# A change to a kernel

A Trainium2 kernel in raw Bass. Each change is traced through the code before it is run; then its result is given, and at the end why.

## The inputs

From the reference program:

~~~python
D_MODEL = 1024
BATCH = 1
SEQ = 512
DEPTH = 1
CHUNK = 64
Q_BLOCK = 128
HEAD_DIM = 64
N_DIFF_HEADS = 4
N_SB_HEADS = 8
DIFF_WIDTH = N_DIFF_HEADS * 2 * HEAD_DIM
SB_WIDTH = N_SB_HEADS * HEAD_DIM
MIX_WIDTH = DIFF_WIDTH + SB_WIDTH
IN_WIDTH = 3 * MIX_WIDTH
D_FF = 4 * D_MODEL
ROPE_THETA = 10000.0
NORM_EPS = 1e-6
N_MOD = 6
DEPTH_2 = 2
N_MIXERS = 2
EXPAND = 2
D_INNER = EXPAND * D_MODEL
CONV_WIDTH = 31
CONV_IN_PROJ = 3 * D_INNER
RET_HEADS = 4
RET_QK_DIM = D_MODEL // RET_HEADS
RET_V_DIM = D_INNER // RET_HEADS
RET_IN_PROJ = 2 * RET_HEADS * RET_QK_DIM + 2 * D_INNER
CHUNK_2 = 128
ROPE_BASE = 10000.0
EPS = 1e-6
N_CONV_LAYERS = (DEPTH_2 + 1) // 2
N_RET_LAYERS = DEPTH_2 // 2
_first_inputs = second_inputs
_narrow_inputs = second_inputs
M_HEADS = 8
M_DQK = 64
M_DV = 128
M_QK = M_HEADS * M_DQK
M_V = M_HEADS * M_DV
M_CONV = 4
S_HEADDIM = 64
S_INNER = D_MODEL
S_HEADS = S_INNER // S_HEADDIM
S_GROUPS = 4
S_STATE = 128
S_CONV = 4
D_FF_3 = 2752
FFN_CONV = 3
def setup_inputs(seed=0):
    out = dict(first_inputs(seed))
    for name, value in second_inputs(seed + 1).items():
        if name != "x":
            out[name + "_2"] = value
    for name, value in third_inputs(seed + 2).items():
        if name != "x":
            out[name + "_3"] = value
    return out
def setup_inputs(seed=0):
    import zlib
    import numpy as np
    out = dict(_drawn_inputs(seed))
    spreads = {}
    factors = {'mix_norm_g': 3.235, 'lambda_q1': 5.858, 'lambda_k2': 8.0, 'diff_subln_g': 4.43}
    for name, (base, spread) in spreads.items():
        noise = np.random.default_rng([zlib.crc32(name.encode()), seed]).standard_normal(out[name].shape)
        drawn = base * np.exp(spread * noise) if base else spread * noise
        out[name] = __import__('jax').numpy.asarray(drawn.astype(out[name].dtype))
    for name, factor in factors.items():
        out[name] = (out[name] * factor).astype(out[name].dtype)
    return out
~~~

## The kernel

This version passes the check below. Parts that the changes do not touch are left out, as marked.

~~~python
import math
from contextlib import ExitStack, contextmanager
import concourse.bass as bass
import numpy as np
from concourse import mybir
F32 = mybir.dt.float32
F32R = mybir.dt.float32r
I32 = mybir.dt.int32
ALU = mybir.AluOpType
ACT = mybir.ActivationFunctionType
AX_X = mybir.AxisListType.X
ds = bass.ds
# ... lines 13 to 15 left out
D = 1024
KC = D // P
TW = 256
# ... lines 19 to 22 left out
D_INNER = 2048
CONV_K = 31
RET_HEADS = 4
M_HEADS, M_CONV = 8, 4
GATE_ROWS = 32
S_HEADS, S_GROUPS, S_CONV = 16, 4, 4
FFN3, FFN3_K = 2752, 3
LAMBDA_INIT = 0.8 - 0.6 * math.exp(0.0)
ALPHA = 2.0 ** 0.25
CONST_SQ = ["ident", "ones", "rot", "diff_mask", "strict", "strict_neg", "neg_upper", "neg_ones", "causal_neg"]
EXP_AND_LOG = "natural_log_exp_and_others"
def constants():
# ... lines 35 to 44 left out
    sq = {
# ... lines 46 to 58 left out
    rope = np.stack([np.cos(ang.astype(np.float64)), np.sin(ang.astype(np.float64))], 1).astype(f)
# ... lines 60 to 82 left out
def col(st, name, c, rows=P):
# ... lines 84 to 86 left out
def sems(nc, ctx, prefix, names):
    taken = {s.num for s in FINISHED}
    made = []
# ... lines 90 to 99 left out
        self.ctx, self.programs, self.inner = ctx, {}, []
# ... lines 101 to 113 left out
    part = Part(ctx)
# ... lines 115 to 122 left out
    part.follow = follow
    return part
def zeroing(steps, passed=None):
    part = Part(ExitStack())
# ... lines 127 to 139 left out
def apart(nc, name, *parts):
    steps = []
    for n, part in enumerate(parts):
        before = meeting(nc, f"{name}{n}")
        for engine in ("sync", "gpsimd"):
            if engine in part.programs:
                before.programs[engine] = before.follow
        steps += [before, part]
    return steps + [meeting(nc, f"{name}_end")]
# ... lines 149 to 155 left out
        for part in parts:
# ... lines 157 to 160 left out
    for part in parts:
# ... lines 162 to 165 left out
def load_parts(nc, st, t):
# ... lines 167 to 174 left out
    moves, r, st.col0 = [], 0, {}
# ... lines 176 to 178 left out
        st.col0[name] = r
# ... lines 180 to 214 left out
    part, beside_weights, columns, lam_part = (Part(c) for c in (ctx, *(ExitStack() for _ in range(3))))
    part.c_act = c_act
    part.first_turned = turned, 1
# ... lines 218 to 221 left out
    def _(act):
# ... lines 223 to 230 left out
        for c in range(KC):
            act.wait_ge(xt_turned, c + 1)
            act.activation(st.X[:, c, :], st.PS[:, c % 4, :], ACT.Copy).then_inc(x_out, 1)
# ... lines 234 to 238 left out
    def _(act):
# ... lines 240 to 245 left out
        act.dma_start(st.skip_row[:, :], t["s_d_3"].to_broadcast([P, S_HEADS])).then_inc(heads_in, 16)
# ... lines 247 to 278 left out
    def _(act):
        act.wait_ge(turned, 2)
        act.activation(st.params[:, P:5 * P], st.PS[:, 4, :], ACT.Copy)
        act.activation(st.params[:, 5 * P:n_rows], st.PS[:, 5, 0:tail_rows], ACT.Copy).then_inc(params_out, 1)
# ... lines 283 to 305 left out
    part.eps_in = params_out, 1
    return part, small_loads, beside_weights, columns, lam_part
def modulation_parts(nc, st, t, c_act, first_turned, norm_sum):
    ctx = ExitStack()
    SLOT = lambda s: st.raw_slot(s) if s < 2 else LATER_SLOT(s - 2)
    LATER_SLOT = lambda s: st.spare[:, 4 * s:4 * s + 4, :].rearrange("p c (h n) -> p (c h) n", h=2)
# ... lines 312 to 320 left out
    sums = st.A[:, 24:24 + len(by_dve), :].rearrange("p c (h n) -> p (c h) n", h=2)
# ... lines 322 to 324 left out
    part, credits, rest, later_v = (Part(c) for c in (ctx, *(ExitStack() for _ in range(3))))
# ... lines 326 to 434 left out
    part.second_slot_free = second_slot_free
    first_slot_read = free[0], rounds + 1 + later // N
    return credits, part, rest, load_later, later_v, later_pe, later_end, first_slot_read
def last_modulation_parts(nc, st, t, name, memory_free):
    ctx = ExitStack()
# ... lines 440 to 446 stand in the diff
    column = lambda n, b: st.PS[:, 7, 2 * (first + n) + b:2 * (first + n) + b + 1]
    w = t["ada_w"][0].rearrange("(k p) n -> p k n", p=P)
    def load(sp):
        sp.wait_ge(*memory_free)
        for n in range(N):
            sp.dma_start(SLOT(n), w[:, :, ds((first + n) * TW, TW)]).then_inc(landed[n], 16)
    def add_up(dve, n):
        dve.wait_ge(landed[n], 16)
        for k in range(KC):
            a = odd if k % 2 else sums[:, n, :]
            if k < 2:
                dve.tensor_scalar(a, SLOT(n)[:, k, :], silu_c[:, k:k + 1], None, ALU.mult)
            else:
                dve.scalar_tensor_tensor(a, SLOT(n)[:, k, :], silu_c[:, k:k + 1], a, ALU.mult, ALU.add)
            if k % 2:
                dve.drain()
        dve.tensor_tensor(sums[:, n, :], sums[:, n, :], odd, ALU.add)
# ... lines 464 to 470 left out
    part = Part(ctx)
# ... lines 472 to 479 left out
def norm_part(nc, st, name, src, width, eps, gain, shift=None, out=None, split=None, centre=False,
# ... lines 481 to 486 left out
    hi_in, lo_in = sems(nc, ctx, name, "hi lo") if split else [None, None]
    scratch = st.spare[:, 0:6, :] if scratch is None else scratch
    mean, rstd = (scratch[:, k, :] for k in (4, 5))
    NSQ = 4
    TOTAL, SUMSQ = (st.PS[:, k, :] for k in banks)
    sq = scratch[:, 0:NSQ, :]
    y = out or tmp or src
    shift_after = bool(shift and out and not silu)
    part = Part(ctx)
    part.out_ready = lambda c: (scaled, c + 1)
    part.ready = lambda k: (lo_in, k + 1)
    @part.tensor
    def _(pe):
# ... lines 500 to 506 left out
        for c in range(n):
            pe.wait_ge(squared, c + 1)
            pe.matmul(SUMSQ, st.ones, sq[:, c % NSQ, :], start=(c == 0), stop=(c == n - 1)).then_inc(added, 1)
    @part.scalar
    def _(act):
        act.drain()
        for c in range(n):
# ... lines 514 to 519 left out
            act.activation(sq[:, c % NSQ, :], src[c], ACT.Square).then_inc(squared, 1)
# ... lines 521 to 523 left out
        act.activation(rstd, sq[:, 0, :], ACT.Exp, scale=-0.5).then_inc(rstd_in, 1)
        def hi(c):
# ... lines 526 to 529 left out
            else:
                act.activation(split[0][c], y[c], ACT.Copy).then_inc(hi_in, 1)
# ... lines 532 to 543 left out
    def _(dve):
# ... lines 545 to 553 left out
        def lo(c):
            dve.wait_ge(hi_in, c + 1)
            dve.scalar_tensor_tensor(split[1][c], y[c], shift[c] if b_folded else 0.0,
                                     split[0][c].bitcast(F32), ALU.add, ALU.subtract).then_inc(lo_in, 1)
# ... lines 558 to 568 left out
def first_norm_parts(nc, st, src, eps, gain, shift, hi, lo, scratch, eps_in):
    ctx = ExitStack()
    squared, added, rstd_in, scaled, hi_in, lo_in = sems(nc, ctx, "n1", "squared added rstd scaled hi lo")
    sums, apply = Part(ctx), Part(ExitStack())
# ... lines 573 to 595 left out
    def _(dve):
        def low(c):
            dve.wait_ge(hi_in, c + 1)
            dve.scalar_tensor_tensor(lo[c], y[c % 2], shift[c], hi[c].bitcast(F32),
                                     ALU.add, ALU.subtract).then_inc(lo_in, 1)
# ... lines 601 to 609 left out
class EarlyNorm:
    def __init__(self, nc, st, name, src_seg, eps, gain, split, shift=None, inner=None, scratch=19):
        self.nc, self.st, self.src, self.eps, self.gain, self.split = nc, st, src_seg, eps, gain, split
        self.shift, self.inner = shift, inner
        self.ctx = ExitStack()
        (self.raw_hi, self.raw_lo, self.squared, self.added, self.total, self.rstd_in, self.made, self.hi_in,
         self.lo_in) = sems(
            nc, self.ctx, name, "raw_hi raw_lo squared added total rstd made hi lo")
        self.shift_total, self.last_total = (1, 2) if shift else (None, 1)
        self.first_made = KC + 1
        if inner:
            self.mixed, self.gained, self.rescaled = sems(nc, self.ctx, name, "mixed gained rescaled")
        A = st.A
# ... lines 623 to 625 left out
        self.acc = [A[:, scratch + k, :] for k in range(n)]
        self.sq = [[A[:, scratch + 2 + 2 * k + j, :] for j in range(2)] for k in range(n)]
        self.wide = A[:, scratch + 6, :]
        self.first = A[:, scratch + 7:scratch + 9, :]
        self.sums = [st.PS[:, 6 + k, :] for k in range(n)]
        self.rstd = st.PS[:, 6, :]
        self.scales = [1.0] if not inner else [None, 1.0]
        src_seg.after = self.after_tile
        self.part = Part(self.ctx)
        self.part.scalar(self.scalar)
        self.part.vector(self.vector)
    def ready(self, k):
# ... lines 638 to 644 left out
    def scalar(self, act):
        st, X = self.st, self.st.X
# ... lines 647 to 656 left out
        def raw(c):
            act.activation(self.RH[c], X[:, c, :], ACT.Copy, scale=self.gain[c]).then_inc(self.raw_hi, 1)
# ... lines 659 to 674 left out
        act.activation(self.rstd, self.acc[0], ACT.Exp, scale=-0.5).then_inc(self.rstd_in, 1)
        act.activation(self.wide, self.acc[0], ACT.Exp, scale=-0.5).then_inc(self.rstd_in, 1)
        if self.inner:
            act.activation(self.inner[2], self.acc[1], ACT.Exp, scale=-0.5).then_inc(self.rstd_in, 1)
        for c in range(8):
            act.wait_ge(self.made, c + 1)
# ... lines 681 to 683 left out
            else:
                act.activation(self.split[0][c], y, ACT.Copy).then_inc(self.hi_in, 1)
        for c in range(8 * bool(self.inner)):
            act.activation(X[:, c, :], X[:, c, :], ACT.Copy, scale=self.inner[3][c]).then_inc(self.gained, 1)
# ... lines 688 to 703 left out
        st, X = self.st, self.st.X
# ... lines 705 to 745 left out
    def take(self, dve, acc, freed):
        st = self.st
        dve.wait_ge(self.rstd_in, 2)
        wide = self.wide.rearrange("p (o n) -> p o n", o=1).to_broadcast([P, 2, S])
        dve.tensor_tensor(self.first, acc, wide, ALU.mult)
        dve.drain().then_inc(freed, 1)
        if self.shift:
            dve.wait_ge(self.total, self.shift_total)
            v = st.vec_sum
            dve.tensor_copy(v[:, 0:4], st.PS[:, 7, 0:4])
            dve.drain()
            parts = v[:, 0:4].rearrange("p (b n) -> p b n", n=2)
            dve.tensor_tensor(v[:, 4:6], parts[:, :, 0], parts[:, :, 1], ALU.add)
            dve.drain()
            for b in range(2):
                dve.tensor_scalar(self.first[:, b, :], self.first[:, b, :], v[:, 4 + b:5 + b], None, ALU.add)
        dve.drain().then_inc(self.made, 1)
        return self.first
class CentredNorm:
    EARLY, HALF = 6, 2
    def __init__(self, nc, st, name, src_seg, eps, gain, bias, split=None, pre=None, scratch=None):
        self.st, self.src, self.gain, self.bias, self.split, self.pre = st, src_seg, gain, bias, split, pre
# ... lines 768 to 778 left out
        spare = lambda k: scratch[:, k, :]
        bank = lambda k: st.PS[:, k, :]
        self.acc, self.rest, self.rest_sq = spare(0), spare(1), spare(2)
        self.sq = [spare(k) for k in ((3, 4, 5, 6, 12, 13, 14, 15) if pre else range(3, 11))]
# ... lines 783 to 787 left out
        src_seg.after = self.after_tile
# ... lines 789 to 791 left out
        self.part = Part(self.ctx)
# ... lines 793 to 799 left out
    def ready(self, k):
# ... lines 801 to 827 left out
        pe.matmul(self.SUMSQ, self.st.ones, self.sq[c], start=(c == 0 and not self.pre),
                  stop=(c == KC - 1)).then_inc(self.summed, 1)
# ... lines 830 to 849 left out
        st, X = self.st, self.st.X
# ... lines 851 to 866 left out
        act.activation(self.pivot, self.TOTAL, ACT.Copy, scale=1.0 / (self.EARLY * P)).then_inc(self.pivot_in, 1)
# ... lines 868 to 879 left out
        act.activation(self.sq[0], self.square_mean, ACT.Ln, bias=st.eps_col(self.eps))
        act.drain()
        act.activation(self.rstd, self.sq[0], ACT.Exp, scale=-0.5).then_inc(self.rstd_in, 1)
# ... lines 883 to 935 left out
def split_part(nc, st, name, src, hi, lo):
    ctx = ExitStack()
    made, hi_in, lo_in = sems(nc, ctx, name, "made hi lo")
    part = Part(ctx)
    part.ready = lambda k: (lo_in, k + 1)
# ... lines 941 to 954 left out
        self.col0, self.act, self.dve, self.more, self.act_more = col0, act, dve, more, act_more
        self.halves = halves
        self.order = order or ("act+dve" if act and dve else "dve" if dve else "act")
        self.takes = takes
        self.stages = self.order in ("act+dve", "dve+act", "gate")
class Seg:
    def __init__(self, w, rhs, rounds, phases, stride=2 * TW, mode="features", row0=0, rows=D, width=TW, ready=None, pieces=None):
        self.w, self.rhs, self.rounds, self.phases, self.mode = w, rhs, rounds, phases, mode
        self.row0, self.rows, self.stride, self.width, self.ready = row0, rows, stride, width, ready
        self.k_order, self.pieces = None, pieces
# ... lines 965 to 967 left out
        self.among = self.own_banks = self.ahead = False
        self.wide, self.amid_wide = mode == "wide", {}
        self.take_bank = None
        self.kept_busy = 0
        self.chunk0 = 0
        for p, ph in enumerate(phases):
# ... lines 974 to 996 left out
    def all_staged(self):
# ... lines 998 to 1000 left out
def tiles(w, rhs, n, col0, act=None, dve=None, **more):
    order, halves = more.pop("order", None), more.pop("halves", None)
    if n == 1:
        s = Seg(w, rhs, 1, [Phase(col0, act, dve, order)], **more)
    else:
        s = Seg(w, rhs, n // 2, [Phase(col0 + p * TW, act, dve, order, halves=halves) for p in range(2)], **more)
    return s
# ... lines 1008 to 1011 left out
def seg_tiles(eng, seg, peel=False):
# ... lines 1013 to 1036 left out
def weights_part(st, ctx, weight_sems, steps):
    landed, freed = weight_sems[0:2], weight_sems[2:4]
    split_done, multiplied, staged, posted, taken, asked, made, rounded, pair_split, bank_done = weight_sems[4:]
# ... lines 1040 to 1062 left out
        before = sum((g.base + q) % 2 == slot for q in range(p))
# ... lines 1064 to 1081 left out
        acc = acc_of(slot if g.own_banks else 0)
# ... lines 1083 to 1095 left out
        ph = g.phases[p]
# ... lines 1097 to 1110 left out
    part = Part(ctx)
    part.inner = [g for g in steps if isinstance(g, Part)]
    @part.sync
    def _(sp):
        def seg(g):
# ... lines 1116 to 1139 left out
    def _(dve):
        def seg(g):
# ... lines 1142 to 1173 left out
    def _(pool):
        pool.nop().then_inc(split_done, SLOTS)
        pool.nop().then_inc(multiplied, SLOTS)
        def seg(g):
# ... lines 1178 to 1203 left out
    def _(pe):
# ... lines 1205 to 1222 left out
        def seg(g):
# ... lines 1224 to 1229 left out
            for t, turn, slot, i, p in seg_tiles(pe, g):
# ... lines 1231 to 1242 left out
                if g.mode == "tokens":
                    order = [(k, rows, b, m) for b, m in blocks for k, rows in parts]
                else:
                    order = [(k, rows, b, m) for k, rows in parts for b, m in blocks]
                for k, rows, b, m in order:
# ... lines 1248 to 1257 left out
                    elif g.ready and b == 0:
                        pe.wait_ge(*g.ready(k))
# ... lines 1260 to 1273 left out
    def _(act):
        for s in range(SLOTS):
            act.nop().then_inc(freed[s], 1)
        def round_stage(g, ph, i, p):
            act.wait_ge(made, g.made_at(i, p))
            act.activation(ph.halves[0][:, ds(i * 4 + (2 * p + g.chunk0), 2), :], st.stage[:, g.stage_of(p), :, :],
                           ACT.Copy).then_inc(rounded, 1)
        def wide(g):
            order = wide_order(g)
# ... lines 1283 to 1293 left out
        def seg(g):
# ... lines 1295 to 1298 left out
            for t, turn, slot, i, p in seg_tiles(act, g):
# ... lines 1300 to 1312 left out
                if early:
                    act.wait_ge(g.early.made, g.early.first_made)
# ... lines 1315 to 1328 left out
def to_chunks(st, c0, func=ACT.Copy, scale=1.0, step=4):
# ... lines 1330 to 1344 left out
def add_to_x(st, gate=None, x_scale=1.0):
# ... lines 1346 to 1357 left out
def rope_parts(nc, st, t, tables_free, groups=((0, 4, 1), (5, 2, 6), (3, 7))):
    ctx = ExitStack()
    tables_in, rotated, by_sin, done = sems(nc, ctx, "rope", "tables_in rotated by_sin done")
# ... lines 1361 to 1367 left out
    def _(sp):
        sp.wait_ge(*tables_free)
        sp.dma_start(st.spare[:, 0:2, :], t["rope"]).then_inc(tables_in, 16)
    def group(chunks_of):
        part = Part(ExitStack())
        @part.tensor
        def _(pe):
            for c in chunks_of:
# ... lines 1376 to 1378 left out
                pe.matmul(ROTATED(c), st.sq["rot"], st.A[:, c, :], start=True, stop=True).then_inc(rotated, 1)
# ... lines 1380 to 1392 left out
def attention_part(nc, st, rope_done, hi, lo):
# ... lines 1394 to 1396 left out
    z_in, logged, sp_in, joined, suffixed, a_in, pv_done, pair_out, opened, hi_in, lo_in = sems(
# ... lines 1398 to 1414 left out
        i = b if i is None else i
        return a[:, START[b] + (i - b) * P:START[b] + (NB - b) * P]
    SPLIT = (4, 0, 5, 1, 6, 2, 7, 3)
# ... lines 1418 to 1423 stand in the diff
    def _(pe):
        def scores(n):
            h, qb = divmod(n, NB)
# ... lines 1427 to 1532 left out
    def _(act):
# ... lines 1534 to 1559 left out
        def copy_pair(c):
            act.wait_ge(pv_done, 2 * c + 2)
            act.activation(st.A[:, 12 + c, :], S_OUT, ACT.Copy).then_inc(pair_out, 1)
# ... lines 1563 to 1571 left out
        def copy_wt(n):
            act.wait_ge(turned, n + 1)
            w = (n % NB + 1) * P
            act.activation(WT(n)[:, 0:w], TURNED[:, 0:w], ACT.Copy).then_inc(wt_copied, 1)
# ... lines 1576 to 1587 left out
        def high(c):
            if c < DH:
                act.wait_ge(head_out, c + 1)
            act.activation(hi[c], RESULT[c], ACT.Copy).then_inc(hi_in, 1)
# ... lines 1592 to 1620 left out
    def _(dve):
# ... lines 1622 to 1664 left out
        def low(c):
            dve.wait_ge(hi_in, SPLIT.index(c) + 1)
            dve.tensor_tensor(lo[c], RESULT[c], hi[c].bitcast(F32), ALU.subtract).then_inc(lo_in, 1)
# ... lines 1668 to 1722 left out
        for part in TWO_PI:
# ... lines 1724 to 1746 left out
def retention_part(nc, st, t):
# ... lines 1748 to 1755 left out
    part, release = Part(ctx), Part(ExitStack())
# ... lines 1757 to 1793 left out
    def _(act):
# ... lines 1795 to 1800 left out
        for h in range(RET_HEADS):
            if h >= 2:
                act.wait_ge(normed, 4 * (h - 1))
            for e in range(4):
# ... lines 1805 to 1808 left out
                act.activation(O(h, e), st.PS[:, 2 + e, :], ACT.Copy).then_inc(copied, 1)
# ... lines 1810 to 1858 left out
def gates_parts(nc, st, rows_ready):
    ctx = ExitStack()
    biased, logged, scanned, turned, m_ready, floor_in = sems(nc, ctx, "gates", "biased logged scanned turned m floor")
    hs = slice(0, M_HEADS)
    g_i, g_f, t1, t2, F, negM, floor, one = (st.A[hs, c, :] for c in range(24, 32))
    part, rest = Part(ctx), Part(ExitStack())
# ... lines 1865 to 1883 left out
    def _(dve):
# ... lines 1885 to 1892 left out
        dve.tensor_copy(st.cols[:, 0:16 * NB].rearrange("p (b n h) -> p n b h", b=NB, n=2),
                        st.PS[:, 6, 0:2 * NB * M_HEADS].rearrange("p (n b h) -> p n b h", n=2, b=NB))
# ... lines 1895 to 1906 left out
    def _(pe):
        pe.wait_ge(scanned, 1)
        pe.wait_ge(floor_in, 1)
        for n, rows in enumerate((g_i, floor)):
            for b in range(NB):
                at = (n * NB + b) * M_HEADS
# ... lines 1913 to 1919 stand in the diff
    V = heads_with_one(st)
    W = lambda h, b: st.spare[:, 4 + 8 * (h % 2) + b, :]
    O = lambda h: st.A[:, 17 + h, :]
# ... lines 1923 to 1932 left out
    part = Part(ctx)
    @part.tensor
    def _(pe):
# ... lines 1936 to 1958 left out
        def turn(h):
            pe.wait_ge(scaled, h + 1)
            if h == 0:
                pe.wait_ge(exped, NB * M_HEADS)
# ... lines 1963 to 1968 left out
        for h in range(M_HEADS):
            j, k0 = h // 2, h % 2 * (KC // 2)
            score(h, 0)
            if h + 1 < M_HEADS:
                spread_floor(h + 1)
            if h % 2:
                beside.products(pe, j, (k0,))
            score(h, 1)
            beside.products(pe, j, (k0 + h % 2,))
            if h == M_HEADS - 1:
# ... lines 1979 to 1982 left out
            beside.products(pe, j, (k0 + 2,) if h % 2 else (k0 + 1, k0 + 2))
            score(h, 2)
            beside.products(pe, j, (k0 + 3,))
            if h == M_HEADS - 1:
                turn(2)
# ... lines 1988 to 1994 stand in the diff
    @part.scalar
    def _(act):
        def squares(h):
# ... lines 1998 to 2009 left out
        def out(h):
            act.wait_ge(turned, h + 1)
            act.activation(O(h), SPREAD(h), ACT.Copy,
                           scale=col(st, "m_norm_g_3", h)).then_inc(head_out, 1)
        act.preload_act_table_set(EXP_AND_LOG)
        for h in range(M_HEADS):
# ... lines 2016 to 2023 left out
            if h and h % 2 == 0:
                beside.take(act, h // 2 - 1)
            if h == M_HEADS - 1:
# ... lines 2027 to 2029 left out
                squares(h - 1)
        out(2)
        out(3)
# ... lines 2033 to 2039 stand in the diff
    def _(dve):
        def keep(h):
            dve.wait_ge(pv_done, h + 1)
# ... lines 2043 to 2093 left out
def steps_parts(nc, st, rows_ready):
# ... lines 2095 to 2100 left out
    part, rest = Part(ctx), Part(ExitStack())
# ... lines 2102 to 2167 left out
    part = Part(ctx)
    part.done = (scaled, 4)
# ... lines 2170 to 2186 left out
def mamba_parts(nc, st, b_ready, c_ready, x_done, beside):
# ... lines 2188 to 2197 left out
    W = lambda h: (st.spare[:, 4, :], st.spare[:, 5, :], st.spare[:, 15, :], st.extra[:, 0, :])[h % 4]
    grown, left, decay = (st.spare[:, 9, 64 * k:64 * k + 64].rearrange("p (b h) -> p b h", b=NB) for k in (1, 2, 3))
    rows = st.Bl[:, 0, :]
# ... lines 2201 to 2210 stand in the diff
    def scores_of(pe, g):
        pe.wait_ge(*c_ready(g))
        for b in range(NB):
            mm = pe.matmul(scores(g)[:, b * P:(b + 1) * P], st.A[:, 24 + g, b * P:(b + 1) * P],
# ... lines 2215 to 2239 left out
    def _(act):
        for b in range(NC):
            act.wait_ge(bt_in, b + 1)
            act.activation(BT[b], st.PS[:, 4 + b, :], ACT.Copy).then_inc(bt_kept, 1)
        act.wait_ge(end_in, 1)
        act.activation(st.spare[:, 9, 192:256], st.PS[:, 7, 0:64], ACT.Copy).then_inc(dec_in, 1)
    def decayed_input(pool, b):
        pool.tensor_tensor(heads_of(XD[b]), heads_of(XT[:, b, :]),
                           left[:, b, :].unsqueeze(2).to_broadcast([P, S_HEADS, 64]), ALU.mult).then_inc(xd_in, 1)
# ... lines 2249 to 2258 left out
    def _(act):
        act.wait_ge(s_in, 1)
        act.activation(STATE[0], S_NEW, ACT.Copy).then_inc(state_in, 1)
        for g in range(2):
            act.wait_ge(cb_in, g + 1)
            act.activation(st.A[:, 24 + g, :], scores(g), ACT.Copy).then_inc(kept, 1)
# ... lines 2265 to 2406 left out
def group_norm_parts(nc, st, src, gain, hi, lo, src_ready):
# ... lines 2408 to 2410 left out
    squares, part = Part(ctx), Part(ExitStack())
    part.ready = lambda k: (done, k + 1)
# ... lines 2413 to 2424 left out
    def _(act):
# ... lines 2426 to 2431 left out
        for c in range(8):
            act.wait_ge(scaled, c + 1)
            act.activation(hi[c], src[c], ACT.Copy).then_inc(hi_in, 1)
# ... lines 2435 to 2452 left out
    part = Part(ctx)
# ... lines 2454 to 2477 left out
        to = out[0].rearrange("(b p) n -> p b n", p=P)
# ... lines 2479 to 2498 left out
def param(st, name, c, m=P):
    return st.params[0:m, ds(c + st.col0[name], 1)]
def conv_tiles(st, w, rhs, n, col0, dst, name, bias, taps, first=0):
# ... lines 2502 to 2509 left out
    return tiles(w, rhs, n, col0, act=act, dve=dve, order="dve+act")
def conv_module_steps(nc, st, w, rhs, rescale):
    ctx = ExitStack()
    products, half_in, begun, gate_free, pool_done, going, summed = sems(
# ... lines 2514 to 2516 left out
    gate = st.spare[:, 3:5, :]
    sums = st.PS[:, 4:8, :]
# ... lines 2519 to 2587 left out
    phases = []
# ... lines 2589 to 2592 left out
    seg = Seg(w, rhs, 4, phases, stride=2 * TW)
    seg.beside = add_products
    seg.first_sums = lambda e: add_half(e, 7, 0)
    seg.last_sums = lambda e: add_half(e, 7, 1)
# ... lines 2597 to 2599 left out
    seg.chunk_ready = lambda c: (summed, c + 1)
    seg.all_posted = lambda: (seg.posted, seg.posted_at(3, 4))
    return clearing, seg
def conv_norm_parts(nc, st, name, src, eps, gain, shift, times, split, conv_in):
    ctx = ExitStack()
    (pivot_in, early_summed, rest_read, rest_summed, centred_p, centred_v, squared, added, var_in, rstd_in, scaled,
     silued, timed, hi_in, lo_in, offset_in, offset_off) = sems(
        nc, ctx, name, "pivot_in early_summed rest_read rest_summed centred_p centred_v squared added var_in "
                       "rstd scaled silued timed hi lo offset_in offset_off")
    n, width = len(src), D_INNER
    EARLY, BY_POOL, HALF, RING = 10, 10, 8, 5
    LATE = (14, 15)
    by_vector = [*LATE, *range(BY_POOL, LATE[0])]
    order = [*range(BY_POOL), *by_vector]
# ... lines 2614 to 2619 left out
    part = Part(ctx)
    part.ready = lambda k: (lo_in, k + 1)
# ... lines 2622 to 2649 left out
    def _(act):
        act.drain()
        act.wait_ge(early_summed, 1)
        act.activation(pivot, TOTAL, ACT.Copy, scale=1.0 / (EARLY * P)).then_inc(pivot_in, 1)
        act.activation(pivot_v, TOTAL, ACT.Copy, scale=1.0 / (EARLY * P)).then_inc(pivot_in, 1)
# ... lines 2655 to 2670 left out
        def hi(c):
            act.wait_ge(timed, c + 1)
            act.activation(split[0][c], src[c], ACT.Copy).then_inc(hi_in, 1)
# ... lines 2674 to 2689 left out
    def low(dve, c):
        dve.wait_ge(hi_in, c + 1)
        dve.scalar_tensor_tensor(split[1][c], src[c], 0.0, split[0][c].bitcast(F32), ALU.add,
                                 ALU.subtract).then_inc(lo_in, 1)
# ... lines 2694 to 2729 left out
        for at_i, at_p, chunk_group in groups:
# ... lines 2731 to 2749 left out
    part.second_half, part.beside = second_half, behind_first_tile
    return part
def gated_ffn_steps(nc, st, t, H, B, first_ready):
    wu, wd = t["w_up_3"][0], t["w_down_3"][0]
    gate, early, val = st.A[:, 0:8, :], st.A[:, 8:10, :], st.PS[:, 4:6, :]
    steps = []
# ... lines 2756 to 2758 left out
    def pair(g, j0, rounds, width, ready, join=False):
# ... lines 2760 to 2775 left out
        def product(e, acc, i, p):
# ... lines 2777 to 2790 left out
            for b, m in enumerate(rows):
                v = val[0:m, b:b + 1, :]
                e.scalar_tensor_tensor(v, v, param(st, "fvb", chunk(i, b), m),
                                       at(gate, b, m), ALU.add, ALU.mult).then_inc(product_in, 1)
# ... lines 2795 to 2798 left out
        def high(e, i, p):
            for b, m in enumerate(rows):
                e.wait_ge(product_in, i * len(rows) + (first_block + b + 1))
                c = ds(i * 2 + (j0 + b), 1)
                e.activation(B[0][0:m, c, :], val[0:m, b:b + 1, :], ACT.Copy).then_inc(high_in, 1)
        c0 = g * D + j0 * P
        seg = Seg(wu, H, rounds, [Phase(c0, act=gate_silu, dve=gate_conv, order="dve+act"),
                                  Phase(FFN3 + c0, dve=product, takes=0, act_more=high)], stride=TW, width=width, ready=ready)
        seg.made_by = 1
# ... lines 2808 to 2816 left out
    for g in range(-(-FFN3 // D)):
        rows = min(D, FFN3 - g * D)
        full, rem = divmod(rows, TW)
        ready = first_ready if g == 0 else None
# ... lines 2821 to 2823 left out
        def made(k, segs=segs, full=full):
            return segs[0].result_ready(k) if k < 2 * full else segs[1].result_ready(k - 2 * full)
        steps += segs
        steps.append(tiles(wd, B, 4, 0, row0=g * D, rows=rows, ready=made,
                           dve=add_to_x(st, x_scale=ALPHA if g == 0 else 1.0)))
    return steps
def program(nc, t, out):
    ctx = ExitStack()
    st = Store()
# ... lines 2833 to 2836 left out
    with ctx:
        base = -(-nc.sbuf_base // 32) * 32
        st.Bh, st.Bl = sb("Bh", [P, KC, S], F32R), sb("Bl", [P, KC, S], F32R)
        st.spare = nc.alloc_sbuf_tensor_at("spare", [P, 2 * KC, S], F32, offset=base)
# ... lines 2841 to 2875 left out
        H, B = (st.Hh, st.Hl), (st.Bh, st.Bl)
# ... lines 2877 to 2882 left out
        def first_steps():
            load, small_loads, beside_weights, columns, lam_part = load_parts(nc, st, t)
            norm_sums, norm1, norm_sum, norm1_ready = first_norm_parts(
                nc, st, X, 1e-6, gcols(0), mcols(0), *halves(H), st.A[:, 16:22, :], load.eps_in)
            slots_free, mod_products, mod_rest, load_later, mod_later, mod_sums, mod_end, slot_read = modulation_parts(
                nc, st, t, load.c_act, load.first_turned, norm_sum)
            w_in = t["w_in"][0]
            dq = tiles(w_in, H, 2, 0, act=to_chunks(st, 0), ready=norm1_ready)
            dk = tiles(w_in, H, 2, 512, act=to_chunks(st, 4))
            dv = wide_tiles(w_in, H, 1, 1024, to_tokens(tokens(8, 4)))
            sq = tiles(w_in, H, 2, 1536, act=to_chunks(st, 12, scale=0.125))
            sk = tiles(w_in, H, 2, 2048, act=to_chunks(st, 16))
            sv = wide_tiles(w_in, H, 1, 2560, to_tokens(tokens(20, 4)))
            beside = ((), (0, 1), (2, 3), (), (4,), (5, 6), (7,), (8, 9), (10,), (11,), (), ())
            for seg, at in ((dq, 0), (dk, 2), (dv, 4), (sq, 6), (sk, 8), (sv, 10)):
                seg.beside_load = lambda sp, i, p, at=at: [load_later(sp, n) for n in beside[at + p]]
            dq.beside_load = lambda sp, i, p: mod_products.second_slot_free(sp) if p == 0 else [small_loads(sp), *(load_later(sp, n) for n in beside[1])]
# ... lines 2900 to 2910 stand in the diff
            @part.vector
            def _(dve):
                vector_halves(st, dve, st.mod[:, 24:32])
# ... lines 2914 to 2919 left out
        def second_steps(attention, done):
            w_out = tiles(t["w_out"][0], H, 4, 0, dve=add_to_x(st, st.mod[:, 16:24]), ready=attention.ready)
            w_out.k_order = attention.k_order
            norm2 = EarlyNorm(nc, st, "n2", w_out, 1e-6, gcols(1), halves(H), shift=mcols(3))
            ffn = []
            for q in range(FF1 // D):
                up = tiles(t["w_ff1"][0], H, 4, q * D, act=staged_copy(st, ACT.Relu),
                           dve=on_stage(st, squared_relu), halves=B, ready=None if q else norm2.ready)
# ... lines 2928 to 2938 stand in the diff
                    ffn += [up, gate_f, down]
                    continue
                ffn += [up, tiles(t["w_ff2"][0], B, 4, 0, row0=q * D, dve=add_to_x(st, st.mod[:, 40:48]),
                                  ready=up.result_ready)]
            rstd3 = st.A[:, 28, :]
            norm4 = EarlyNorm(nc, st, "n4", ffn[-1], 1e-6, [st.gain_3_4[:, c:c + 1] for c in range(KC)], halves(H),
                              inner=([st.gain_3_4[:, KC + c:KC + c + 1] for c in range(KC)], 1e-6, rstd3,
# ... lines 2946 to 2959 left out
            conv_out = [tiles(t["conv_w_out_2"][0], rhs, 4, 0, row0=n * D, dve=add_to_x(st),
                              ready=lambda k, n=n: norm5.ready(8 * n + k)) for n, rhs in enumerate((H, B))]
# ... lines 2962 to 2965 left out
            queries = tiles(rw, H, 4, 0, act=to_chunks(st, 0), order="gate", ready=norm6.ready)
            queries.early = norm6
            keys = tiles(rw, H, 4, 1024, act=to_chunks(st, 8, scale=256 ** -0.5), order="gate")
            tables, sines, turn = rotary_parts(
                nc, st, t, norm5.ready(2), lambda c: queries.act_ready(c) if c < 8 else keys.act_ready(c - 8))
            retention, release = retention_part(nc, st, t)
            return [
                shift_columns(), w_out, zeroing(done, attention.first_head_done), norm2.part, *ffn, norm4.part, clearing, conv_in, norm5,
                rescaled(), conv_out[0], tables, conv_out[1], norm6.part, sines, queries, keys, turn,
                wide_tiles(rw, H, 4, 2048, to_tokens(tokens(16, 16))),
                *apart(nc, "ret", retention)[:-1], release]
        w3 = t["w_in_3"][0]
        M_QK, M_V = 512, 1024
        at_v, at_o, at_i = 2 * M_QK, 2 * M_QK + M_V, 2 * M_QK + 2 * M_V
        at_z = at_i + 2 * M_HEADS
        at_xbc = at_z + D
# ... lines 2982 to 2990 stand in the diff
                return e.activation(st.A[:, 2 * p:2 * p + 2, :], acc, ACT.Silu)
            def gated_o(first):
                return lambda i, p: o[:, 2 * p:2 * p + 2, ds(i + first, 1), :].rearrange("p b i n -> p (b i) n")
# ... lines 2994 to 3005 left out
            gate0 = tiles(rw, H, 4, 4096, act=gate, dve=to_parts)
            gate1 = tiles(rw, H, 4, 4096 + D, act=gate, dve=to_a)
            second = split_part(nc, st, "rs", A(8, 8), *halves(H))
            out0 = tiles(ro, B, 4, 0, dve=add_to_x(st), ready=gate0.result_ready)
# ... lines 3010 to 3024 stand in the diff
        def hold_z(e, acc, i, p):
            for b in range(2):
                ins = e.activation(held_z[b], acc[:, b, :], ACT.Copy)
            return ins
        first_z = tiles(w3, H, 1, at_z, act=hold_z)
        first_z.among = first_z.own_banks = True
        def fourth_steps():
# ... lines 3032 to 3036 left out
            def o_tiles(first, n):
# ... lines 3038 to 3041 left out
                seg = Seg(w3, H, 1, [Phase(at_o + (first + p) * TW, sigmoid, dve, halves=B) for p in range(n)])
                seg.chunk0 = 2 * first
                return seg
            first_o, o = o_tiles(0, 1), o_tiles(1, 3)
            first_o.ahead = first_o.own_banks = True
            def o_ready(chunk):
# ... lines 3048 to 3055 stand in the diff
            def other_gate():
                part = Part(ExitStack())
                @part.scalar
                def _(act):
                    for j, x in enumerate(waiting):
                        act.activation(st.A[:, 2 * j:2 * j + 2, :], x, ACT.Sigmoid)
# ... lines 3062 to 3071 stand in the diff
                             for k in range(2))
            first_inputs = mamba_inputs_part(nc, st, "mx0", 0, values.act_ready, (steps_rest.cols_in, 1))
            inputs = first_inputs, mamba_inputs_part(nc, st, "mx1", 4, values.act_ready, first_inputs.done)
            turn, front, kept_early, last_input, mamba = mamba_parts(
# ... lines 3076 to 3082 stand in the diff
                values, steps_rest,
                keys[0], inputs[0], keys[1], inputs[1], queries[0], turn, kept_early, queries[1], front, first_z, last_input,
                mamba, mamba_end]
        def fifth_steps():
# ... lines 3087 to 3116 left out
            w_out = tiles(t["w_out_3"][0], H, 4, 0, dve=add_to_x(st, x_scale=ALPHA), ready=p_b.result_ready)
# ... lines 3118 to 3128 left out
        start, steps = first_steps()
        attention = steps[-1]
        more = second_steps(attention, [*start, *steps[:-1]])
        steps += more[:-1] + [zeroing([attention, *more[:-3]])] + more[-1:] + third_steps()
        steps += fourth_steps() + fifth_steps()
        stage(nc, *start, weights_part(st, weight_ctx, weight_sems, steps))
# ... lines 3135 to 3147 left out
~~~

## The check

Each version is built for the chip and then run in the instruction-level simulator with its race detector on. The run must end, and the outputs must be finite and agree with the reference within bounds. A version can fail by a data race, a semaphore race, a deadlock, NaN or inf, wrong values, a read of memory that it has not written, or a refusal by the build. The simulator fills memory that was never written with NaN and refuses most reads of bytes that still belong to an earlier tile. The race detector takes semaphore waits and drains, with what follows from them, as order. Queue order serves between TensorE's matmuls and transposes, except in the row-tile case below; on another engine it does not order a compute instruction's write after an earlier compute instruction's read, whatever the distance. It also counts as data races, when nothing orders them, two engines on one PSUM bank and 32-partition quadrant, reads included; two matmuls from different row tiles of one tiling mode into one bank and quadrant; and two Pool instructions in which different Q7 cores both read or both write the same 16 partitions, the cores being counted from each operand's start partition. A wait on an engine's compute instruction covers its earlier compute instructions. Most reads of SBUF or PSUM bytes last written under another tensor's name are refused, padding included.

## Change 1, to the kernel above

~~~diff
--- before.py
+++ after.py
@@ -440,7 +440,7 @@
     N, first = D // TW, 5 * D // TW
     landed = sems(nc, ctx, name, " ".join(f"landed{n}" for n in range(N)))
     added, summed = sems(nc, ctx, name, "added summed")
-    SLOT = lambda n: st.A[:, 4 * n:4 * n + 4, :].rearrange("p c (h n) -> p (c h) n", h=2)
+    SLOT = lambda n: st.spare[:, (4 * n + 8) % 16:(4 * n + 8) % 16 + 4, :].rearrange("p c (h n) -> p (c h) n", h=2)
     sums = st.A[:, 16:18, :].rearrange("p c (h n) -> p (c h) n", h=2)
     odd = st.extra[:, 0, 0:TW]
     silu_c = st.small[:, 8:8 + KC]
@@ -1418,6 +1418,7 @@
     RESULT = [st.A[:, c if c < 4 else 8 + c, :] for c in range(KC)]
     part = Part(ctx)
     part.ready = lambda k: (lo_in, SPLIT.index(k) + 1)
+    part.all_split = lo_in, KC
     part.k_order = SPLIT
     part.first_head_done = head_out, 1
     @part.tensor
@@ -1913,7 +1914,7 @@
                 mm = pe.transpose(st.PS[:, 6, at:at + M_HEADS], rows[:, b * P:(b + 1) * P], st.ident[hs, hs])
         mm.then_inc(turned, 1)
     return part, rest
-def mlstm_part(nc, st, beside, rows_beside, next_beside):
+def mlstm_part(nc, st, beside, next_beside):
     ctx = ExitStack()
     (scored, spread, exped, weighted, pv_done, kept, squared, measured, rstd_in, scaled, turned, head_out) = sems(
         nc, ctx, "ml", "scored spread exped weighted pv kept squared measured rstd scaled turned head_out")
@@ -1988,7 +1989,6 @@
                 turn(3)
             score(h, 3)
         values(M_HEADS - 1)
-        rows_beside.products(pe, 0, range(KC))
         next_beside.products(pe, 0, range(KC))
         for h in range(GROUP, M_HEADS):
             turn(h)
@@ -2033,7 +2033,6 @@
         beside.take(act, M_HEADS // 2 - 1)
         squares(M_HEADS - 1)
         rstd(1)
-        rows_beside.take(act, 0)
         for h in range(GROUP, M_HEADS):
             out(h)
     @part.vector
@@ -2201,10 +2200,10 @@
     pick = lambda h: st.Bl[:, 1, h:h + 1].to_broadcast([P, P])
     R = S_HEADS // S_GROUPS
     NC = NB - 1
-    scores = lambda g: st.PS[:, (4, 5, 2, 3)[g], :]
-    sums = lambda h: st.PS[:, (6, 7, 4, 5)[h] if h < 4 else h % 2, :]
+    scores = lambda g: st.PS[:, (4, 5, 0, 1)[g], :]
+    sums = lambda h: st.PS[:, (6, 7, 4, 5)[h] if h < 4 else 2 + h % 2, :]
     S_NEW = st.PS[:, 6:8, :].rearrange("p c n -> p (c n)")
-    inner = lambda c: st.PS[:, 2 + c % 2, :]
+    inner = lambda c: st.PS[:, c % 2, :]
     cross = lambda c: st.PS[:, 4 + c % 2, 0:NC * P]
     heads_of = lambda a: a.rearrange("p (h n) -> p h n", n=64)
     turn, front, kept_early, last_input, part = (Part(c) for c in (*(ExitStack() for _ in range(4)), ctx))
@@ -2900,11 +2899,11 @@
             dq.by_pairs = True
             dq.kept_busy = 8
             rope_tables, rope, rope_done = rope_parts(nc, st, t, slot_read)
-            between, behind = [rope[1].programs.pop("tensor"), mod_sums[3].programs.pop("tensor")], rope[2].programs.pop("tensor")
-            sv.amid_wide = {(1, 0): lambda pe: [program(pe) for program in between], (1, 2): behind}
+            sv.amid_wide = {(0, 3): rope[1].programs.pop("tensor"), (1, 0): mod_sums[3].programs.pop("tensor"),
+                            (1, 1): rope[2].programs.pop("tensor")}
             attention = attention_part(nc, st, rope_done, *halves(H))
             return (slots_free, load, norm_sums, mod_products, mod_rest), [
-                norm1, lam_part, mod_later, dq, beside_weights, dk, dv, mod_sums[0], columns, sq, mod_sums[1], rope_tables, sk, mod_sums[2], rope[0], sv,
+                norm1, lam_part, mod_later, dq, beside_weights, dk, dv, mod_sums[0], columns, sq, mod_sums[1], sk, rope_tables, mod_sums[2], rope[0], sv,
                 rope[1], rope[2], mod_end, attention]
         def shift_columns():
             part = Part(ExitStack())
@@ -2928,11 +2927,12 @@
                 if q == 0:
                     up.early = norm2
                     gate_f, load_gate, add_gate, sum_gate = last_modulation_parts(
-                        nc, st, t, "gf", (norm2.made, norm2.first_made))
-                    up.beside_load = lambda sp, i, p: load_gate(sp) if (i, p) == (1, 0) else None
-                    more = {(0, 1): (0,), (1, 0): (1, 2), (1, 1): (3,)}
-                    for ph in up.phases:
-                        ph.more = lambda dve, i, p: [add_gate(dve, n) for n in more.get((i, p), ())]
+                        nc, st, t, "gf", attention.all_split)
+                    w_out.beside_load = lambda sp, i, p: load_gate(sp) if (i, p) == (1, 1) else None
+                    more = {(w_out, 0, 0): 0, (w_out, 0, 1): 1, (w_out, 1, 0): 2, (up, 0, 1): 3}
+                    for seg in (w_out, up):
+                        for ph in seg.phases:
+                            ph.more = lambda dve, i, p, seg=seg: add_gate(dve, more[seg, i, p]) if (seg, i, p) in more else None
                     down = Seg(t["w_ff2"][0], B, 1, [Phase(p * TW, dve=add_to_x(st, st.mod[:, 40:48])) for p in range(4)],
                                ready=up.result_ready)
                     down.within = lambda pe, i, p, k: sum_gate(pe) if (p, k) == (1, 4) else None
@@ -2982,9 +2982,13 @@
         at_dt = at_xbc + 2 * D
         at_ga = at_dt + S_HEADS
         at_gb = at_ga + D
-        def two_gates(e, acc, i, p):
+        def gates_and_steps(e, acc, i, p):
+            e.activation(st.extra[0:S_HEADS, 1, :], acc[2 * GATE_ROWS:2 * GATE_ROWS + S_HEADS, 0, :], ACT.Copy)
             e.activation(st.A[0:M_HEADS, 24, :], acc[0:M_HEADS, 0, :], ACT.Copy)
             return e.activation(st.A[0:M_HEADS, 25, :], acc[GATE_ROWS:GATE_ROWS + M_HEADS, 0, :], ACT.Copy)
+        row_pieces = [(0, at_i, M_HEADS), (GATE_ROWS, at_i + M_HEADS, M_HEADS), (2 * GATE_ROWS, at_dt, S_HEADS)]
+        head_rows = tiles(w3, H, 1, at_i, width=2 * GATE_ROWS + S_HEADS, act=gates_and_steps, order="gate",
+                          pieces=[row_pieces])
         def third_steps():
             o = st.A[:, 16:32, :].rearrange("p (b i) n -> p b i n", i=4)
             def gate(e, acc, i, p):
@@ -3010,15 +3014,14 @@
             out1 = tiles(ro, H, 4, 0, row0=D, dve=add_to_x(st), ready=second.ready)
             norm7_8 = CentredNorm(nc, st, "n78", out1, 1e-5, pcols("in_ln_g_3", 8), pcols("in_ln_b_3", 8), halves(H),
                                   pre=(pcols("final_norm_2", 8), 1e-6))
-            gate_rows = tiles(w3, H, 1, at_i, width=GATE_ROWS + M_HEADS, act=two_gates, order="gate",
-                              ready=norm7_8.ready, pieces=[[(GATE_ROWS * n, at_i + n * M_HEADS, M_HEADS) for n in range(2)]])
+            head_rows.ready = norm7_8.ready
             convolved = conv_tiles(st, w3, H, 4, 0, 0, "mc", "m_conv_b_3", M_CONV)
             convolved.beside = norm7_8.beside
-            gate_rows.kept_busy = 18
-            gates, gates_rest = gates_parts(nc, st, gate_rows.all_staged)
+            head_rows.kept_busy = 18
+            gates, gates_rest = gates_parts(nc, st, head_rows.all_staged)
             return [
                 gate0, gate1, second, out0, out1, norm7_8.part,
-                gate_rows, gates,
+                head_rows, gates,
                 convolved,
                 wide_tiles(w3, H, 2, at_v, to_heads(st)), gates_rest]
         held_z = [st.spare[:, 6, :], st.extra[:, 1, :]]
@@ -3048,8 +3051,6 @@
                 if chunk < 2:
                     return first_o.posted, first_o.posted_at(0, 0)
                 return o.posted, o.posted_at(0, chunk // 2 - 1)
-            def dt_row(e, acc, i, p):
-                return e.activation(st.extra[0:S_HEADS, 1, :], acc[0:S_HEADS, 0, :], ACT.Copy)
             waiting = [st.spare[:, 8:10, :], st.spare[:, 10:12, :], st.spare[:, 2:4, :], st.A[:, 29:31, :]]
             def wait_for_sigmoid(e, acc, i, p):
                 return e.activation(waiting[2 * i + p], acc, ACT.Copy)
@@ -3062,10 +3063,9 @@
                     act.drain()
                 return part
             ga = tiles(w3, H, 4, at_ga, act=wait_for_sigmoid)
-            dt_rows = tiles(w3, H, 1, at_dt, width=S_HEADS, act=dt_row, order="gate")
-            ga.among = dt_rows.among = dt_rows.own_banks = True
-            before_memory, memory, after_memory = apart(nc, "mem", mlstm_part(nc, st, ga, dt_rows, first_o))
-            steps, steps_rest = steps_parts(nc, st, dt_rows.all_staged)
+            ga.among = True
+            before_memory, memory, after_memory = apart(nc, "mem", mlstm_part(nc, st, ga, first_o))
+            steps, steps_rest = steps_parts(nc, st, head_rows.all_staged)
             values = conv_tiles(st, w3, H, 4, at_xbc, 16, "sc", "s_conv_b_3", S_CONV)
             keys, queries = ([conv_tiles(st, w3, H, 1, at_xbc + D + (2 * k + n) * TW, 24 + 4 * k + 2 * n, "sc",
                                          "s_conv_b_3", S_CONV, first=KC + 4 * k + 2 * n) for n in range(2)]
@@ -3076,7 +3076,7 @@
                 nc, st, lambda g: keys[g // 2].act_ready(0), lambda g: queries[g // 2].act_ready(0), inputs[1].done, first_z)
             mamba_end = apart(nc, "mamba", mamba)[-1]
             return [
-                before_memory, ga, dt_rows, memory, after_memory,
+                before_memory, ga, memory, after_memory,
                 other_gate(), first_o, o,
                 tiles(t["p_a_3"][0], B, 4, 0, dve=gated, ready=o_ready),
                 steps,
~~~

### Trace

1. The hunks, in order.
- `SLOT(n)` of the late gate weights moves from `st.A` chunks 0..15 to `st.spare` chunks 8..11, 12..15, 0..3, 4..7 for n = 0..3.
- `part.all_split = lo_in, KC` names the eighth low half of attention.
- `mlstm_part` loses `rows_beside`, its PE products and its ACT take.
- In mamba, `scores` goes to banks 4, 5, 0, 1, late `sums` to 2 and 3, and `inner` to 0 and 1.
- The PE programs of `rope[1]`, `mod_sums[3]`, `rope[2]` sit at wide points (0,3), (1,0), (1,1). `rope_tables` follows `sk`.
- The gate load is hung on `w_out` (1,1). The sums run at `w_out` (0,0), (0,1), (1,0) and `up` (0,1).
- `head_rows` replaces `gate_rows` and `dt_rows`: width 80, three pieces, and `st.extra[0:16, 1, :]` is written early.
- `ga` stays beside mlstm without `dt_rows`, and `steps_parts` waits `head_rows.all_staged`.

2. Slot addresses. (4n+8)%16 gives 8, 12, 0, 4, so the four slots are disjoint and fill all 16 chunks of `spare`. Each chunk is 512 fp32, and four chunks viewed as 8 by 256 match the source `[P, 8, 256]`. `spare` lies at `base`, where `Bh` and `Bl` are also placed: chunks 0..7 are taken as `Bh`, 8..15 as `Bl`. The DMA writes and the DVE reads both use the name `spare`, so the name rule is met as long as nothing writes these bytes as `Bh` or `Bl` in between.

3. Does the load overwrite attention's use of `spare`? `load` does `sp.wait_ge(*memory_free)`, now `lo_in` at 8. `low(c)` increments it once per chunk, on DVE, after `hi_in`. ACT makes the last `hi`, that of chunk 3, after `head_out`, and PE's last products precede that. The check lets a wait on an engine's compute instruction cover its earlier compute instructions, so DVE is covered directly, and ACT through `hi_in`. Any Pool use of `spare` there is in left-out lines.

4. Does the FFN overwrite a slot before it is summed? `up` writes B by chunk `i*4 + 2*p`: (0,0) touches 0..1, (0,1) 2..3, (1,0) 4..5, (1,1) 6..7, in both halves.
- Slots 0 and 1 (`Bl`) and slot 2 (`Bh` 0..3) are read by DVE during `w_out`, before `up` writes any of B.
- Slot 3 is `Bh` 4..7, read at `up` (0,1). Its first overwrite is `round_stage` at (1,0), behind `act.wait_ge(made, g.made_at(i, p))`.
- DVE makes that value for (1,0) after its (0,1) work, and `add_up` drains at k = 7 after the last slot read.
The distance is one tile, and `made` closes it.

5. Do the sums collide with norm2? `sums` is A 16..17 and `odd` is `extra` 0. `EarlyNorm` with `scratch=19` takes A 19 onward: acc 19, squares 21..22, wide 25, first 26..27. A 16..17 held attention keys, whose readers finish before `lo_in` reaches 8. DVE writes them only after `landed[0]`, which follows that wait. The raw halves in lines 623 to 625 are left out. Since the slots have left A 0..15, the old wait on `norm2.made` for those chunks is no longer needed by them.

6. Does DVE at `w_out` tile 0 wait for a load that SP cannot reach? `add_up(dve, 0)` waits `landed[0]`, which is issued beside the load of tile 3. Tile 3 reuses the raw slot of tile 1, so SP needs `split_done` for tile 1, which is raised on Pool when tile 1's raw weights have been split. Two slots (`(g.base + q) % 2`) let tile 1 be split while tile 0 is multiplied, so that read need not pass DVE's tile 0. The old code needed `split_done` of tile 0 at DVE tile 1, one step looser on each side. The exact order of SP's wait and Pool's split is in lines 1116 to 1139 and 1178 to 1203, left out. The printed lines show no cycle, but this is a tight place.

7. The lambda `lambda dve, i, p, seg=seg` binds `seg` early. `more` has four keys, each n once, and `more` is not rebound in the printed lines. Calls with other keys return None. `sum_gate` stays in `down`, after all four sums.

8. Rope. `rope_tables` is a sync program whose wait is `slot_read`. `rope[0]`, its first reader, still comes later, after `mod_sums[2]`. `sk` reads nothing of `spare` 0..1 in printed lines. The order on PE stays rope[0], rope[1], `mod_sums[3]`, rope[2]. The waits and banks in lines 1361 to 1378 are left out, so whether the move to (1,1) waits on a later DVE group cannot be settled here.

9. `head_rows`: rows 0..7, 32..39, 64..79, width 64 + 16 = 80. ACT reads `acc[64:80]` starting at partition 64, a quadrant start, and writes `extra` at partition 0. Output is fp32 of one bank, 512 columns. The gap columns feed only unread output partitions. All three copies are ACT and the last returned one carries the increment, which covers the earlier ones. The landed count for three pieces is in left-out lines; the old tile already had two.

10. Does `extra` 1 survive until `steps`? Printed writers are this copy and `held_z[1]` through `first_z`, which follows `steps` and `steps_rest` in the list. Mamba's `W` uses `extra` 0. `waiting` uses `spare` 8..11, 2..3 and A 29..30. No printed line overwrites it between. `all_staged` is a count of the shared weight semaphores, reached once and not lowered in printed lines.

11. Parity. One tile (`dt_rows`) disappears, so every later tile changes slot. From `first_o` to `first_z` lie 1+3+4+4+4 = 16 tiles, so both have the same parity. `acc_of(slot if g.own_banks else 0)` therefore moves both to the other bank pair. Mamba formerly used banks 2 and 3 for `inner` and 0 and 1 for late `sums`. The diff exchanges exactly these, so `first_z` keeps its relation to them: `first_z` moves to 2..3 and `inner` to 0..1.

12. Does `first_o` meet mlstm on its new pair? It runs where `dt_rows` ran, after `values(M_HEADS - 1)`, on the pair `dt_rows` had. `dt_rows` filled only 16 partitions of one bank, while `first_o` fills both banks. `SPREAD(h)`, used by `turn(h)` for the last heads, is defined in left-out lines. A clash on the second bank would be a PSUM conflict, but no printed line shows one. The removed take held no wait that `out(h)` needs: `out` waits `turned` itself.

13. Weighing. No printed line gives a failure. The riskiest new access is slot 3 in `spare` 4..7, closed by the `made` wait before `round_stage` at (1,0). The unresolved places are the second bank of `first_o` beside mlstm (a race), and the early DVE wait at `w_out` (0,0) or rope's PE move (a hang). The matched exchange of mamba's banks fits the parity shift, so a pass is forecast with moderate confidence.

Verdict before the run: it passes the check (chance of passing: 66 in 100).

### Result

The version passed the check. It also gave the right result on a Trainium2 chip.

## Why change 1 passed

A near version read memory that it had not written, or went out of bounds:

~~~text
RuntimeError: Attempt to read data for sbuf tensor spare_49 (id: 8) accessed memory that's potentially conflicting with
  - Bh (line 2835, 
~~~

From that version to this one:

~~~diff
--- before.py
+++ after.py
@@ -441,5 +441,5 @@
     landed = sems(nc, ctx, name, " ".join(f"landed{n}" for n in range(N)))
     added, summed = sems(nc, ctx, name, "added summed")
-    SLOT = lambda n: st.spare[:, 4 * (n + 1) % 16:4 * (n + 1) % 16 + 4, :].rearrange("p c (h n) -> p (c h) n", h=2)
+    SLOT = lambda n: st.spare[:, (4 * n + 8) % 16:(4 * n + 8) % 16 + 4, :].rearrange("p c (h n) -> p (c h) n", h=2)
     sums = st.A[:, 16:18, :].rearrange("p c (h n) -> p (c h) n", h=2)
     odd = st.extra[:, 0, 0:TW]
~~~

The easiest place to break is the last gate slot, which DVE sums only at `up` tile (0,1), when `up` has begun to fill `B` over the same bytes.

`round_stage` writes `ds(i * 4 + (2 * p + g.chunk0), 2)`: (0,0) takes chunks 0 to 1, (0,1) takes 2 to 3, (1,0) takes 4 to 5. The passing `(4 * n + 8) % 16` gives slots 8, 12, 0, 4. Slot 3 is thus `spare` 4 to 7, first overwritten at (1,0). ACT waits there for `made`, which DVE posts after its (0,1) work. Slots 0 to 2 are summed during `w_out`, before `up` yields anything.

The near version's `4 * (n + 1) % 16` gives 4, 8, 12, 0. Slot 3 is then `spare` 0 to 3, whose chunks 0 to 1 receive (0,0)'s rounded result as `Bh` before or around the sum at (0,1). The message, a read of `spare` conflicting with `Bh`, fits that. It does not print the reader, so `add_up(dve, 3)` is the likely one.

The deciding rule comes from the stated check: most reads of bytes last written under another tensor's name are refused. The tile order comes from the code. On a chip the near version would likely sum overwritten weights; not run.

The trace in hindsight. The forecast was right. Step 4 decided it: it placed slot 3 in `Bh` 4 to 7, listed the chunks written by each `up` tile and closed the overwrite with `made`. The near version fails on exactly that margin. The pass settles step 6's doubt about a cycle through SP and `landed[0]`, step 8's about rope's PE programs, step 9's about three pieces landing, and step 12's about `first_o` on two banks beside mlstm, the last only as far as the race detector and one chip result show. Steps 3, 5, 6, 8, 9 and 12 leaned partly on left-out lines and mostly said so.

To carry over. When DMA staging slots move into memory that a later stage fills under another name, list for each slot the tile that reads it last and the tile that first overwrites it; each slot must sit where the filling is ordered after its last read.
